# A change to a kernel

A Trainium2 kernel in raw Bass. Each change is traced through the code before it is run; then its result is given, and at the end why.

## The inputs

From the reference program:

~~~python
D_MODEL = 2048
BATCH = 1
SEQ = 256
DEPTH = 1
S5_WIDTH = D_MODEL // 2
S5_GROUP = 16
S5_GROUPS = S5_WIDTH // S5_GROUP
S5_STATE = 64
S5_DT_MIN = 0.001
S5_DT_MAX = 0.1
DN_HEADS = 8
DN_DK = 128
DN_DV = 128
DN_QK_WIDTH = DN_HEADS * DN_DK
DN_V_WIDTH = DN_HEADS * DN_DV
DN_CONV = 4
DN_CHUNK = 64
DN_DT_MIN = 0.001
DN_DT_MAX = 0.1
FFN_DIM = 5632
FFN_CONV = 3
NORM_EPS = 1e-6
OFF_U = S5_WIDTH
OFF_QKV = OFF_U + 2 * DN_QK_WIDTH + DN_V_WIDTH
OFF_Z = OFF_QKV + DN_V_WIDTH
OFF_BETA = OFF_Z + DN_HEADS
OFF_ALPHA = OFF_BETA + DN_HEADS
OFF_GS = OFF_ALPHA + D_MODEL
N_IN = OFF_GS + D_MODEL
SPLITS = [OFF_U, OFF_QKV, OFF_Z, OFF_BETA, OFF_ALPHA, OFF_GS]
GRID_W = 64
CTX_LEN = 256
D_MIX = D_MODEL
D_ATTN = D_MIX // 2
D_RWKV = D_MIX - D_ATTN
HEAD_DIM = 64
N_HEADS_A = D_ATTN // HEAD_DIM
N_KV_HEADS = 4
GQA_GROUP = N_HEADS_A // N_KV_HEADS
WINDOW = 128
BLOCK = 128
BAND = BLOCK + 2 * WINDOW
ROPE_BASE = 10000.0
RWKV_HEAD = 64
N_HEADS_R = D_RWKV // RWKV_HEAD
def setup_inputs(seed=0):
    out = dict(first_inputs(seed))
    for name, value in second_inputs(seed + 1).items():
        if name != "x":
            out[name + "_2"] = value
    return out
def setup_inputs(seed=0):
    import zlib
    import numpy as np
    out = dict(_drawn_inputs(seed))
    spreads = {}
    factors = {'mix_norm_w': 4.271,
     's5_log_dt': 38.352,
     's5_a_re': 64.0,
     's5_a_im': 38.128,
     's5_b_re': 52.584,
     's5_b_im': 54.912,
     's5_c_re': 53.32,
     's5_c_im': 53.736,
     'dn_norm_w': 8.0,
     'ffn_norm_w': 3.855,
     'final_norm_w': 2.742,
     'ada_b_2': 2.781,
     'norm1_g_2': 5.249,
     'norm2_g_2': 26.113,
     'attn_sink_2': 8.0,
     'w_up_2': 13.557,
     'k_k_2': 200.0,
     'k_a_2': 5.173,
     'lnx_g_2': 172.43,
     'lnx_b_2': 200.0,
     'w0_2': 3.664}
    for name, (base, spread) in spreads.items():
        noise = np.random.default_rng([zlib.crc32(name.encode()), seed]).standard_normal(out[name].shape)
        drawn = base * np.exp(spread * noise) if base else spread * noise
        out[name] = jnp.asarray(drawn.astype(out[name].dtype))
    for name, factor in factors.items():
        out[name] = (out[name] * factor).astype(out[name].dtype)
    return out
~~~

## The kernel

This version passes the check below. Parts that the changes do not touch are left out, as marked.

~~~python
import concourse.bass as bass
from concourse import mybir
from contextlib import ExitStack
import numpy as np
F32 = mybir.dt.float32
F32R = mybir.dt.float32r
U32 = mybir.dt.uint32
ALU = mybir.AluOpType
ACT = mybir.ActivationFunctionType
AX = mybir.AxisListType
ds = bass.ds
P = 128
T = 256
# ... lines 14 to 20 left out
C = 64
# ... lines 22 to 28 left out
DECAY = float(np.float32(np.exp(-0.5)))
# ... lines 30 to 33 left out
    def did(self, name):
        assert self.names[self.k % len(self.names)] == name, (self.names[self.k % len(self.names)], name)
        self.k += 1
        return self.sem
    def at(self, i, name):
        return self.sem, i * len(self.names) + (self.names.index(name) + 1)
    def before(self, i, bodies=1):
# ... lines 41 to 65 left out
def program(nc, d):
    ctx = ExitStack()
    with ctx:
        base = (nc.sbuf_base + 63) // 64 * 64
        def sb(name, shape, offset, dt=F32):
            return nc.alloc_sbuf_tensor_at(name, [P] + list(shape), dt, offset=base + int(offset * KB))
# ... lines 72 to 83 left out
        var = sb("var", [T], 85.5)
# ... lines 85 to 91 left out
        H0, A0, TMP = 87.75, 119.75, 191.75
# ... lines 93 to 160 left out
        pa = [ctx.enter_context(nc.psum_tensor(f"pa{n}", [P, 512], F32)) for n in range(4)]
# ... lines 162 to 169 left out
        nv = steps("nv", "var rec h0 h1 h2 h")
# ... lines 171 to 197 left out
        def products(pe, rnd, k, tiles, bank, act_hi, act_lo, first, last, turn=None):
# ... lines 199 to 209 left out
        def project(pe, phase, rounds, act_hi, act_lo, k_tiles, r_off=0, t_off=0, split=None):
            per = 8 if k_tiles == 8 else 4
            with pe.Fori(0, rounds) as i:
                rnd = i + (ROUND0[phase] + r_off)
                for k in range(8):
                    o = k if k_tiles == 8 else k // 2
                    half = 0 if k_tiles == 8 else k % 2
# ... lines 217 to 244 left out
        def norm_dve(dve, n, w, out, x=x):
# ... lines 246 to 251 left out
            for t in range(KD):
                last = dve.scalar_tensor_tensor(out[:, t, :], x[:, t, :], w(t), rstd[:], ALU.mult, ALU.mult)
                if t % 4 == 3:
                    last.then_inc(nv.did(("h0", "h1", "h2", "h")[t // 4]), 1)
        def split_act(act, m, out_hi, n, shift=None):
            for q in range(4):
# ... lines 258 to 261 left out
                else:
                    for t in range(4 * q, 4 * q + 4):
                        last = act.activation(out_hi[:, t, :], hf[:, t, :], ACT.Identity, bias=shift(t))
                    last.then_inc(sa.did(f"hi{q}"), 1)
        def split_dve(dve, m, out_lo, out_hi, shift=None):
            for q in range(4):
                s = slice(4 * q, 4 * q + 4)
                dve.wait_ge(*sa.at(m, f"hi{q}"))
                if shift is None:
                    last = dve.tensor_tensor(out_lo[:, s, :], hf[:, s, :], out_hi[:, s, :].bitcast(F32), ALU.subtract)
                else:
                    for t in range(4 * q, 4 * q + 4):
                        last = dve.scalar_tensor_tensor(out_lo[:, t, :], hf[:, t, :], shift(t),
# ... lines 275 to 326 left out
        def load_ada(sp):
            def load(block, c, slot):
                sp.dma_start(ada_slots[slot], d["ada"][ds(block * 4 + c, 1)].rearrange("a p w -> p (a w)"))\
                  .then_inc(ada_landed[slot], 16)
# ... lines 331 to 455 left out
        def s5_dve(dve):
# ... lines 457 to 466 left out
            with dve.Fori(0, 8) as i:
                turns(i, 0)
                dve.wait_ge(s5_ct_in, i * 16 + 16)
                for q in range(4):
# ... lines 471 to 474 left out
                    re, im = s_ct[:, q, 0, :], s_ct[:, q, 1, :]
# ... lines 476 to 580 left out
        def rows_dve(dve, link):
# ... lines 582 to 589 left out
            for c in range(NCH):
                last = dve.tensor_tensor_scan(d_rows[H8, 0, c * C:c * C + C], ones[H8, 0:C],
# ... lines 592 to 658 left out
        def narrow(bank, first=0):
            return bank[:, first:first + 4 * C].rearrange("p (m s) -> p m s", m=4)
        def all4(mask):
            return k_masks[:, mask:mask + 1, :].broadcast_to([P, 4, C])
# ... lines 663 to 725 left out
        def dn_act(act):
            with act.Fori(0, 4) as i:
# ... lines 728 to 736 left out
                for a in range(2):
                    for t in range(2):
                        m = a * 2 + t
                        last = act.activation(d_bv[:, m, :], pa[3][:, m * P:m * P + P], ACT.Copy,
                                              scale=d_cols[:, t, 1, ds(i * 2 + a, 1)])
# ... lines 742 to 753 left out
        def dn_dve(dve):
            def b2(n):
                return pa[n][:].rearrange("p (a t) -> p a t", a=2)
            with dve.Fori(0, 4) as i:
                dve.wait_ge(*dnv.before(i))
                for a in range(2):
                    last = dve.tensor_scalar(d_sel[H8, a], d_rows[H8], ident[H8, ds(i * 2 + a, 1)], None, ALU.mult)
                last.then_inc(dnv.did("sel"), 1)
                dve.wait_ge(*dnp.at(i, "gc"))
                for a in range(2):
                    for t in range(2):
                        last = dve.tensor_scalar(d_e1[:, 2 * a + t, :], pa[0][:, a * T + t * P:a * T + t * P + P],
# ... lines 766 to 777 left out
                for a in range(2):
                    for t in range(2):
                        m = a * 2 + t
                        last = dve.tensor_scalar(d_kd[:, m, :], pa[3][:, m * P:m * P + P],
# ... lines 782 to 787 left out
                dve.tensor_tensor(i_a[:], b4(0), i_a[:], ALU.mult).then_inc(dnv.did("at"), 1)
# ... lines 789 to 796 left out
                for c in range(NCH):
# ... lines 798 to 800 left out
                    bv = d_bv[r].rearrange("p (a t) n -> p a t n", a=2)[:, :, t, :]
# ... lines 802 to 804 left out
                    for a in range(2):
                        last = dve.scalar_tensor_tensor(d_s[:, a, :], d_s[:, a, :], d_el[:, a, c:c + 1],
                                                        pa[3][:, a * P:a * P + P], ALU.mult, ALU.add)
                    last.then_inc(dnv.did(f"st{c}"), 1)
                dve.wait_ge(*dnp.at(i, "sum"))
                dve.tensor_scalar(d_kg[:], b2(0), 1.0 / P, EPS, ALU.mult, ALU.add).then_inc(dnv.did("var"), 1)
# ... lines 811 to 818 left out
        def dn_pe(pe):
# ... lines 820 to 824 left out
            with pe.Fori(0, 4) as i:
# ... lines 826 to 843 left out
                pe.wait_ge(*dna.at(i, "bv"))
# ... lines 845 to 871 left out
        T2 = 2 * T
        zkv = sb("zkv", [16, T2], A0 + 32)
        zk, zv = zkv[:, 0:8, :], zkv[:, 8:16, :]
        zl = sb("zl", [2, T2], A0 + 64)
        kv = sb("kv", [4, T2], A0 + 68)
        zg = sb("zg", [2, T], A0 + 76)
# ... lines 878 to 887 left out
        t_band = sb("t_band", [2, T2], H0 + 16.5)
        t_pt = sb("t_pt", [4, 4, P], H0 + 20.5)
        t_dg = sb("t_dg", [4, P], H0 + 28.5)
        t_st = sb("t_st", [4, 4], H0 + 30.5)
        def pair(name, shape, offset, size):
            return [sb(f"{name}{e}", shape, offset + e * size) for e in range(2)]
# ... lines 894 to 922 stand in the diff
            return range(NCH) if e == 0 else range(NCH - 1, -1, -1)
        xc_in = sem("xc_in")
        att_in, rwk_in = sem("att_in"), sem("rwk_in")
        k_up_in, k_gate_in = sem("k_up_in"), sem("k_gate_in")
        rop = steps("rope_pe", "rot")
        rov = steps("rope_dve", "sin cos add")
        vtp, vta = sem("att_v_pe"), sem("att_v_act")
        ata = steps("att_act", "q p0 p1 p2 p3 e t0 t1 t2 t3 o")
# ... lines 931 to 937 stand in the diff
                for n in per_chunk(s, x == "l" and s == NCH - 1, x == "c" and s == 0):
                    out += [n.format(e=e, s=s) if "{e}" in n else n.format(s=s) for e in range(2)]
            return " ".join(first + out)
        def lat(x, names):
            return names if x == "l" else ""
        pre_p = {x: steps(f"pre_p_{x}", "s0 s1 a0 a1 vt bk0 bk1 hd im0 im1 nt0 nt1 hv nv0 nv1 "
                          + lat(x, "bh ab0 ab1 kh ak0 ak1 ") + "sum " + lat(x, "bonus")) for x in "cl"}
        pre_a = {x: steps(f"pre_a_{x}", "s0 s1 a0 a1 vt gi0 gp0 g0 bk0 gi1 gp1 g1 bk1 nv0 nv1 sqrt") for x in "cl"}
# ... lines 946 to 951 left out
        ch_a = {x: steps(f"ch_a_{x}", by_chunk([], lambda s, end, zero: ["u{e}_{s}"], x)) for x in "cl"}
        ch_v = {x: steps(f"ch_v_{x}", " ".join(
            ("" if x == "c" and s == 0 else f"ur0_{s} ur1_{s} ")
            + ("" if x == "l" and s == NCH - 1 else "sa0_0 sa1_0" if x == "c" and s == 0
               else f"sa0_{s} sa1_{s} sb0_{s} sb1_{s}") for s in range(NCH))) for x in "cl"}
        po_p, po_a, po_v = steps("po_p", "mean gate var"), steps("po_a", "y0 gt sq sqrt"), \
            steps("po_v", "y1 yc eps rec n1 n2 add out")
        k0a, k0v, k0p = steps("k0_act", "sqrt"), steps("k0_dve", "kq sq eps rec kk"), steps("k0_pe", "sum")
# ... lines 960 to 967 stand in the diff
            def piece(rnd, k, o, half, wide, turn):
                tiles = [(s, half * 8 + s) for s in range(8)]
                if not wide:
                    return products(pe, rnd, k, tiles, o % 4, h_hi, h_lo, half == 0, half == 1, turn)
                if turn is not None:
# ... lines 973 to 1017 left out
                dve.tensor_tensor(tile(j), tile(j), t_rot[:], ALU.add).then_inc(rov.did("add"), 1)
# ... lines 1019 to 1073 left out
        def att_dve(dve, g):
            with dve.Fori(0, 4) as i:
# ... lines 1076 to 1082 left out
                for n in range(4):
                    dve.wait_ge(*atv.at(b, f"s{n}"))
                    dve.tensor_reduce(t_st[:, 0, n:n + 1], t_s[:, n, :], AX.X, ALU.max).then_inc(atv.did(f"m{n}"), 1)
# ... lines 1086 to 1089 left out
                dve.tensor_tensor(st[3], sink, st[0], ALU.subtract).then_inc(atv.did("d"), 1)
# ... lines 1091 to 1098 left out
        def ffn_up_act(act, phase, f, round_act):
            def body(i, rnd, k):
# ... lines 1101 to 1108 left out
                if k % 4 == 3:
                    act.wait_ge(ff_prod, j + (KF * f + 1))
                    settle(act)
                    act.activation(f_hi[:, ds(j, 1), :], conv_v[:], ACT.Copy).then_inc(ff_hi, 1)
            round_act(act, phase, 22, body)
        def ffn_up_dve(dve, phase, f, round_dve, conv):
            def body(i, rnd, k):
# ... lines 1116 to 1121 left out
                if k % 4 == 3:
# ... lines 1123 to 1135 left out
                    dve.tensor_tensor(f_lo[:, ds(j, 1), :], conv_v[:], f_hi[:, ds(j, 1), :].bitcast(F32),
                                      ALU.subtract).then_inc(ff_lo, 1)
# ... lines 1138 to 1166 left out
        def half(a):
            return slice(64 * a, 64 * a + 64)
        def off(x):
            return 0 if x == "c" else T
        def rk_pool(pool):
            def load(j, n, landed):
                pool.dma_start(k_w[:, n:n + 2], d["rk_w"][ds(j, 1), :, n:n + 2, :].rearrange("a p n c -> p (a n) c"))\
                    .then_inc(landed, 16)
            load(0, 0, k_up_in)
            load(0, 2, k_gate_in)
            with pool.Fori(1, 8) as j:
                pool.wait_ge(*pre_p["l"].at(j - 1, "a1"))
                settle(pool)
                load(j, 0, k_up_in)
                pool.wait_ge(*po_p.at(j - 1, "gate"))
                settle(pool)
                load(j, 2, k_gate_in)
        def woven(**streams):
            for turn in PERIOD:
                stream = streams.get(turn)
# ... lines 1187 to 1212 stand in the diff
            elif not first_unit(j, x):
                pe.wait_ge(*pre_v["l"].at(j - 1, "kk"))
            settle(pe)
            for n, name in enumerate("sa"):
                for e in range(2):
                    pe.matmul(I[e][:, n * T:n * T + T], k_w[half(e), n, :], zl[half(e), n, H], start=True, stop=True)\
# ... lines 1219 to 1224 stand in the diff
            yield
            for e in range(2):
# ... lines 1227 to 1232 stand in the diff
                        mm = pe.transpose(I[3 - e][:, o:o + P], src[e][:, n * P:n * P + P], ident[:])
# ... lines 1234 to 1241 stand in the diff
                    for r in range(2):
                        mm = []
                        for e in range(2):
                            a = e ^ swap
                            o = (2 * a + n) * C
                            mm.append(pe.matmul(bank[e][half(r), o:o + C], here(w[e], a, n, r), here(m[e], a, n, r),
                                                start=True, stop=True))
                return mm
            pe.wait_ge(*V.at(j, "ah1"))
            pe.wait_ge(*A.at(j, "a1"))
            heads(0, I[0:2], (k_bh[0], k_ah[1]), (k_ah[0], k_bh[1]))
            pe.wait_ge(*A.at(j, "bk1"))
            heads(0, I[2:4], k_kh, k_ah)[1].then_inc(Q.did("hd"), 1)
            yield
            pe.wait_ge(*Q.at(j, "hd"))
            for e, mm in enumerate(heads(1, I[0:2], (k_bh[0], k_ah[1]), (k_ah[0], k_bh[1]))):
                mm.then_inc(Q.did(f"im{e}"), 1)
# ... lines 1259 to 1261 left out
            pe.wait_ge(*V.at(j, "nt1"))
            for swap in range(2):
                if swap:
                    pe.wait_ge(*Q.at(j, "hv"))
                settle(pe)
                for a in range(2):
                    for n in range(2):
                        mm = []
# ... lines 1270 to 1276 stand in the diff
                mm[e].then_inc(Q.did(f"nv{e}"), 1)
            if x == "l":
                pe.wait_ge(*V.at(j, "rh1"))
                heads(0, I[0:2], k_bh, k_rh)[1].then_inc(Q.did("bh"), 1)
                pe.wait_ge(*Q.at(j, "bh"))
                for e, mm in enumerate(heads(1, I[0:2], k_bh, k_rh)):
                    mm.then_inc(Q.did(f"ab{e}"), 1)
            yield
            if x == "l":
                pe.wait_ge(*V.at(j, "ab1"))
                heads(0, I[0:2], k_kh, k_rh)[1].then_inc(Q.did("kh"), 1)
                pe.wait_ge(*Q.at(j, "kh"))
                for e, mm in enumerate(heads(1, I[0:2], k_kh, k_rh)):
                    mm.then_inc(Q.did(f"ak{e}"), 1)
            pe.wait_ge(*V.at(j, "sq"))
            pe.wait_ge(*A.at(j, "nv0"))
            pe.matmul(I[2][:, 0:T], k_bd[:], k_nrm[:], start=True, stop=True).then_inc(Q.did("sum"), 1)
            if x == "l":
                pe.wait_ge(*A.at(j, "nv1"))
# ... lines 1296 to 1304 stand in the diff
                    settle(act)
                    act.activation(out[e][:], I[e][:, n * T:n * T + T], ACT.Sigmoid,
                                   bias=par[:, ds(j + (COL[col] + 8 * e), 1)]).then_inc(A.did(f"{'sa'[n]}{e}"), 1)
            yield
            act.wait_ge(*Q.at(j, "vt"))
            act.activation(k_vt[:, B], two(I[2]), ACT.Copy).then_inc(A.did("vt"), 1)
            for e in range(2):
# ... lines 1312 to 1318 stand in the diff
                   .then_inc(A.did(f"bk{e}"), 1)
            yield
            yield
# ... lines 1322 to 1335 stand in the diff
            def signal(ins, name):
                ins.then_inc(V.did(name), 1)
            def scale(name, e=0):
                return par[:, ds(j + (COL[name] + 8 * e), 1)]
            def tile(v, h=H):
                return v[:, ds(j, 1), h].rearrange("p a t -> p (a t)")
            zr_j = tile(zr, slice(0, T))
            signal(dve.tensor_copy(k_vs[:], tile(zv)), "vs")
            yield
            for e in range(2):
                dve.wait_ge(*A.at(j, f"s{e}"))
                s, b = (k_s[e][:], k_cs[e][:]) if e == 0 else (k_s[e][:, ::-1], k_cs[e][:, ::-1])
                then(dve.tensor_tensor_scan(b, k_rst[:], s, 0.0, ALU.mult, ALU.add), f"cs{e}")
                signal(dve.tensor_tensor(k_gp[e][:], k_cs[e][:], k_s[e][:], ALU.subtract), f"sm{e}")
                dve.wait_ge(*A.at(j, f"a{e}"))
                then(dve.tensor_scalar(k_kd[e][:], k_a[e][:], 1.0, scale("k_a"), ALU.subtract, ALU.mult), f"t{e}")
                then(dve.scalar_tensor_tensor(k_kd[e][:], k_kd[e][:], 1.0, tile(zk), ALU.add, ALU.mult), f"kd{e}")
                then(dve.tensor_tensor(k_bh[e][:], k_kk[:, H], k_a[e][:], ALU.mult), f"b0{e}")
                dve.wait_ge(*A.at(j, f"gi{e}"))
# ... lines 1355 to 1361 stand in the diff
                yield
# ... lines 1363 to 1369 stand in the diff
                other, raw_k, kk_col = cols_of("l"), tile(zk, cols_of("l")), scale("k_k")
            else:
                other = cols_of("c")
                raw_k = zkv[:, ds(j + 1, 1), other].rearrange("p a t -> p (a t)")
                kk_col = par[:, ds(j + (COL["k_k"] + 1), 1)]
            then(dve.tensor_scalar(k_kk[:, other], raw_k, kk_col, None, ALU.mult), "kq")
            signal(dve.tensor_tensor(k_nrm[:], k_kk[:, other], k_kk[:, other], ALU.mult), "sq")
            yield
            yield
# ... lines 1379 to 1385 stand in the diff
                signal(dve.tensor_tensor(k_nt[e][:], narrow(I[2 + e]), all4(m), ALU.mult), f"nt{e}")
            yield
            if x == "l":
# ... lines 1389 to 1406 stand in the diff
            signal(dve.tensor_tensor(k_kk[:, other], k_kk[:, other], k_nrm[:], ALU.mult), "kk")
            yield
        def inverse_pe(pe, j, x):
            yield
            pe.wait_ge(j_done[1][1], inv_no(j, x) * 17 + 3)
# ... lines 1412 to 1419 left out
        def inverse_dve(dve, j, x):
            dve.wait_ge(*pre_v[x].at(j, "im1"))
            inv_first_dve(dve, inv_no(j, x), jinv[x])
            yield
            for l in range(1, 6):
                inv_mask_dve(dve, inv_no(j, x), jinv[x], l)
# ... lines 1426 to 1433 stand in the diff
                    for e in range(2):
# ... lines 1435 to 1446 stand in the diff
                    c = order(e)[s]
                    r, n = half(c % 2), c // 2
                    if zero:
                        pe.wait_ge(*pre_a[x].at(j, f"nv{e}"))
                    else:
# ... lines 1452 to 1458 stand in the diff
                yield
# ... lines 1460 to 1481 stand in the diff
                    r = half(order(e)[s] % 2)
                    act.wait_ge(*ch_p[x].at(j, f"u{e}_{s}"))
# ... lines 1484 to 1491 stand in the diff
                    for e in range(2):
                        c = order(e)[s]
# ... lines 1494 to 1500 stand in the diff
                for e in range(2):
# ... lines 1502 to 1509 stand in the diff
                       .then_inc(V.did(f"sa{e}_{s}"), 1)
                for e in range(2):
# ... lines 1512 to 1542 stand in the diff
            yield
# ... lines 1544 to 1550 stand in the diff
            def scale(name):
                return par[:, ds(j + COL[name], 1)]
            dve.wait_ge(*po_a.at(j, "y0"))
            dve.wait_ge(*ch_p["l"].at(j, f"d1_{NCH - 1}"))
            dve.tensor_tensor(k_y[:], X[1][:, T:T2], k_y[:], ALU.add).then_inc(po_v.did("y1"), 1)
# ... lines 1556 to 1572 stand in the diff
            yield
        def first_keys_dve(dve):
            dve.tensor_scalar(k_kk[:, 0:T], zk[:, 0, 0:T], pcol("k_k"), None, ALU.mult).then_inc(k0v.did("kq"), 1)
            dve.wait_ge(*k0v.at(0, "kq"))
            dve.tensor_tensor(k_nrm[:], k_kk[:, 0:T], k_kk[:, 0:T], ALU.mult).then_inc(k0v.did("sq"), 1)
            dve.wait_ge(*k0p.at(0, "sum"))
            dve.tensor_scalar(k_nrm[:], pa[2][:, 0:T], 1e-12, None, ALU.max).then_inc(k0v.did("eps"), 1)
            dve.wait_ge(*k0a.at(0, "sqrt"))
            dve.reciprocal(k_nrm[:], k_nrm[:]).then_inc(k0v.did("rec"), 1)
            dve.wait_ge(*k0v.at(0, "rec"))
            dve.tensor_tensor(k_kk[:, 0:T], k_kk[:, 0:T], k_nrm[:], ALU.mult).then_inc(k0v.did("kk"), 1)
# ... lines 1584 to 1590 left out
        def after_rwkv(sp):
            sp.wait_ge(*po_v.before(8))
        def block2_sp(sp):
# ... lines 1594 to 1597 left out
            sp.wait_ge(*nv.at(6, "h"))
            sp.dma_start(d["out"], x[:]).then_inc(out_done, 16)
            sp.wait_ge(out_done, 16)
        def block2_pool(pool):
            pool.wait_ge(*nv.at(2, "h"))
# ... lines 1603 to 1611 left out
        def block2_act(act, round_act):
            act.wait_ge(*nv.at(2, "h"))
# ... lines 1614 to 1619 left out
            def on_kv(i, rnd, k):
                if k % 2:
                    act.wait_ge(used, rnd * 8 + k + 1)
                    settle(act)
                    act.activation(kv[:, ds(k // 2, 1), :], po[k // 2][:], ACT.Copy).then_inc(free[k // 2], 1)
# ... lines 1625 to 1640 left out
            act.activation(zg[:, 0, :], zg[:, 0, :], ACT.Sigmoid).then_inc(low_a, 1)
            act.activation(zg[:, 1, :], zg[:, 1, :], ACT.Sigmoid).then_inc(low_a, 1)
            act.wait_ge(*k0v.at(0, "eps"))
            act.activation(k_nrm[:], k_nrm[:], ACT.Sqrt).then_inc(k0a.did("sqrt"), 1)
            rk_act(act)
            act.wait_ge(*po_v.before(8))
            for n, src in enumerate((q, zr)):
                for m in range(2):
                    s = slice(8 * n + 4 * m, 8 * n + 4 * m + 4)
                    act.activation(o_hi[:, s, :], src[:, 4 * m:4 * m + 4, :], ACT.Copy).then_inc(sa.did(f"hi{2 * n + m}"), 1)
# ... lines 1651 to 1888 left out
        def _(dve):
# ... lines 1890 to 1907 left out
            def conv(dve, out, bank, w, taps, at):
                src = po[bank]
                ins = dve.tensor_scalar(out, src[:, 0:T], w(taps - 1), None, ALU.mult)
                for n, j in enumerate(range(taps - 2, -1, -1)):
# ... lines 1912 to 1914 left out
                    ins = dve.scalar_tensor_tensor(out[:, s:T], src[:, 0:T - s], w(j), out[:, s:T],
# ... lines 1916 to 2033 left out
    before = same & (t[:, None] < t[None, :])
# ... lines 2035 to 2039 left out
def layout(i):
# ... lines 2041 to 2044 left out
    ab = w_in[:, 5120:5136]
    two = np.arange(16)
# ... lines 2047 to 2136 left out
def constants2(out):
# ... lines 2138 to 2147 left out
    out["k_rst"] = np.tile((np.arange(T) % C != 0).astype(np.float32), (P, 1))
# ... lines 2149 to 2166 left out
~~~

## The check

Each version is built for the chip and then run in the instruction-level simulator with its race detector on. The run must end, and the outputs must be finite and agree with the reference within bounds. A version can fail by a data race, a semaphore race, a deadlock, NaN or inf, wrong values, a read of memory that it has not written, or a refusal by the build. The simulator fills memory that was never written with NaN and refuses most reads of bytes that still belong to an earlier tile.

## Change 1, to the kernel above

~~~diff
--- before.py
+++ after.py
@@ -894,29 +894,29 @@
         R2, R3, R4, RAW = A0 + 16, A0 + 68, A0 + 78.25, 32
         k_s, k_a, k_kd = pair("k_s", [T], H0, 1), pair("k_a", [T], H0 + 2, 1), pair("k_kd", [T], H0 + 4, 1)
         k_cs, k_gi, k_gp = pair("k_cs", [T], H0 + 6, 1), pair("k_gi", [T], H0 + 8, 1), pair("k_gp", [T], H0 + 10, 1)
-        j_a, j_p = pair("j_a", [4, C], H0 + 12, 1), pair("j_p", [4, C], H0 + 14, 1)
-        j_work, k_nt = pair("j_work", [4, C], H0 + 16, 1), pair("k_nt", [4, C], H0 + 18, 1)
+        k_nt = pair("k_nt", [4, C], H0 + 8, 1)
+        k_x, k_bo = k_s[0], k_a[0]
+        k_bh, k_kh = pair("k_bh", [T], H0 + 12, 1), pair("k_kh", [T], H0 + 14, 1)
+        j_a = {x: pair(f"j_a_{x}", [4, C], H0 + 16 + 2 * n, 1) for n, x in enumerate("cl")}
         j_inv = {x: pair(f"j_inv_{x}", [4, C], H0 + 20 + 2 * n, 1) for n, x in enumerate("cl")}
-        k_nv = {x: pair(f"k_nv_{x}", [2, P], H0 + 24 + 2 * n, 1) for n, x in enumerate("cl")}
-        k_bh, k_kh = pair("k_bh", [T], H0 + 28, 1), pair("k_kh", [T], H0 + 30, 1)
-        k_ah = pair("k_ah", [T2], R2, 2)
-        k_rh = pair("k_rh", [T], R2 + 4, 1)
-        k_g = pair("k_g", [T2], R2 + 6, 2)
-        k_kk = sb("k_kk", [T2], R2 + 10)
-        k_vt = sb("k_vt", [4, P], R2 + 12)
-        k_y = sb("k_y", [T], R2 + 14)
-        k_ln = sb("k_ln", [T], R2 + 15)
+        j_p, j_work = pair("j_p", [4, C], 76, 1), pair("j_work", [4, C], 78, 1)
+        k_ah, k_g = pair("k_ah", [4, T], H0 + 24, 4), pair("k_g", [4, T], R2, 4)
+        k_vt = sb("k_vt", [8, P], R2 + 8)
+        k_rh = pair("k_rh", [2, T], R2 + 12, 2)
+        k_bk = pair("k_bk", [2, 8, P], RAW, 8)
+        k_nv = pair("k_nv", [4, 2, P], 16, 4)
+        k_ab, k_ak = pair("k_ab", [2, 4, C], 24, 2), pair("k_ak", [2, 4, C], 60, 2)
         k_masks = sb("k_masks", [11, C], R3)
-        k_bd = sb("k_bd", [P], R3 + 5)
-        k_w = sb("k_w", [4, P], R3 + 5.5)
-        k_rst = sb("k_rst", [T], R4)
-        k_nrm, k_gt, k_bv, k_bo, k_x = (sb(n, [T], R4 + 1 + o)
-                                        for o, n in enumerate(("k_nrm", "k_gt", "k_bv", "k_bo", "k_x")))
-        k_ur, k_u, k_st = (pair(n, [P], R4 + o, 0.5) for n, o in (("k_ur", 6), ("k_u", 7), ("k_st", 8)))
-        k_S = pair("k_S", [P], 84.5, 0.5)
-        k_vs = sb("k_vs", [T], 85.5)
-        k_bk = pair("k_bk", [2, 4, P], RAW, 4)
-        k_ab, k_ak = pair("k_ab", [4, C], RAW + 8, 1), pair("k_ak", [4, C], RAW + 10, 1)
+        k_bd = sb("k_bd", [P], R3 + 2.75)
+        k_w = sb("k_w", [4, P], R3 + 3.25)
+        k_vs = sb("k_vs", [T], R3 + 5.25)
+        k_st = pair("k_st", [P], R3 + 6.25, 0.5)
+        k_rst, k_nrm, k_gt = (sb(n, [T], R4 + o) for o, n in enumerate(("k_rst", "k_nrm", "k_gt")))
+        k_bv = sb("k_bv", [2, T], R4 + 3)
+        k_y, k_ln = sb("k_y", [T], R4 + 5), sb("k_ln", [T], R4 + 6)
+        k_kk = sb("k_kk", [T2], R4 + 7)
+        k_u = [sb("k_u0", [P], R3 + 7.25), sb("k_u1", [P], R4 + 9)]
+        k_S, k_ur = pair("k_S", [P], 84.5, 0.5), pair("k_ur", [P], 85.5, 0.5)
         o_hi = sb("o_hi", [KD, T], H0, F32R)
         o_lo = sb("o_lo", [KD, T], H0 + 16, F32R)
         def order(e):
@@ -931,7 +931,7 @@
         atv = steps("att_dve", "s0 s1 s2 s3 m0 m1 m2 m3 c n d den r g0 g1 g2 g3")
         atp = steps("att_pe", "s0 s1 s2 s3 t0 t1 t2 t3 o")
         low_a = sem("low_act")
-        PERIOD = "V C V C C V C V C C V C V C C V C V C P C V P O V P O V P O P O P O P P P".split()
+        PERIOD = ("O C V C P O V C V C O P V C O C V P V C C P V O C P V C P V C P V C P V C P").split()
         def by_chunk(first, per_chunk, x):
             out = []
             for s in range(NCH):
@@ -960,8 +960,8 @@
         X, I, inv_bank = (pa[2], po[2]), (pa[0], po[0], pa[1], po[1]), (pa[3], po[3])
         j_half = sem("jinv_half")
         j_done = [(sem(f"jinv_pe{e}"), sem(f"jinv_dve{e}")) for e in range(2)]
-        jinv = {x: [j_done[0] + ((j_a[0][:], j_work[0][:], j_inv[x][0][:], j_p[0][:]), (inv_bank[0], inv_bank[0]), "tt"),
-                    j_done[1] + ((j_a[1][:], j_inv[x][1][:], j_work[1][:], j_p[1][:]), (inv_bank[1], inv_bank[1]), "t")] for x in "cl"}
+        jinv = {x: [j_done[0] + ((j_a[x][0][:], j_work[0][:], j_inv[x][0][:], j_p[0][:]), (inv_bank[0], inv_bank[0]), "tt"),
+                    j_done[1] + ((j_a[x][1][:], j_inv[x][1][:], j_work[1][:], j_p[1][:]), (inv_bank[1], inv_bank[1]), "t")] for x in "cl"}
         def mix_scales(dve, link, row, scale, g):
             link(dve.scalar_tensor_tensor(nscale[:, row, :], scale, 1.0, pcol(g, 0, KD), ALU.add, ALU.mult))
         def project2(pe):
@@ -1187,26 +1187,32 @@
                 if stream is not None:
                     next(stream, None)
         def phases(eng, prep, inverse, chunk, post):
-            woven(P=prep(eng, 0, "c"))
-            woven(V=inverse(eng, 0, "c"), P=prep(eng, 0, "l"))
-            with eng.Fori(0, 7) as j:
-                woven(C=chunk(eng, j, "c"), V=inverse(eng, j, "l"), P=prep(eng, j + 1, "c"))
-                woven(C=chunk(eng, j, "l"), V=inverse(eng, j + 1, "c"), P=prep(eng, j + 1, "l"), O=post(eng, j))
-            woven(C=chunk(eng, 7, "c"), V=inverse(eng, 7, "l"))
-            woven(C=chunk(eng, 7, "l"), O=post(eng, 7))
+            def tile(j, q, behind=True):
+                woven(C=chunk(eng, j, "c", q), V=inverse(eng, j, "l"), P=prep(eng, j + 1, "c", 1 - q),
+                      O=post(eng, j - 1, 1 - q) if behind else None)
+                woven(C=chunk(eng, j, "l", q), V=inverse(eng, j + 1, "c"), P=prep(eng, j + 1, "l", 1 - q))
+            woven(P=prep(eng, 0, "c", 0))
+            woven(V=inverse(eng, 0, "c"), P=prep(eng, 0, "l", 0))
+            tile(0, 0, False)
+            with eng.Fori(0, 3) as i:
+                tile(i * 2 + 1, 1)
+                tile(i * 2 + 2, 0)
+            woven(C=chunk(eng, 7, "c", 1), V=inverse(eng, 7, "l"), O=post(eng, 6, 0))
+            woven(C=chunk(eng, 7, "l", 1))
+            woven(O=post(eng, 7, 1))
+        def slot(x, q):
+            return 2 * q + (x == "l")
         def inv_no(j, x):
             return j * 2 + (x == "l")
         def cols_of(x):
             return slice(off(x), off(x) + T)
-        def blocks_of(x):
-            return slice(2 * (x == "l"), 2 * (x == "l") + 2)
         def two(bank, first=0):
             return bank[:, first:first + T].rearrange("p (n c) -> p n c", n=2)
         def first_unit(j, x):
             return isinstance(j, int) and j == 0 and x == "c"
-        def prep_pe(pe, j, x):
+        def prep_pe(pe, j, x, q):
             A, V, Q = pre_a[x], pre_v[x], pre_p[x]
-            H = cols_of(x)
+            H, U = cols_of(x), slot(x, q)
             pe.wait_ge(k_up_in, j * 16 + 16)
             if x == "l":
                 pe.wait_ge(*pre_v["c"].at(j, "kk"))
@@ -1219,6 +1225,9 @@
                       .then_inc(Q.did(f"{name}{e}"), 1)
             yield
             pe.wait_ge(*V.at(j, "vs"))
+            behind = x == "c" and not (isinstance(j, int) and j < 2)
+            if behind:
+                pe.wait_ge(*po_a.at(j - 2, "gt"))
             for n in range(2):
                 mm = pe.transpose(I[2][:, n * P:n * P + P], k_vs[:, n * P:n * P + P], ident[:])
             mm.then_inc(Q.did("vt"), 1)
@@ -1227,6 +1236,8 @@
                 pe.wait_ge(*V.at(j, f"kh{e}"))
                 if e:
                     pe.wait_ge(*A.at(j, "vt"))
+                elif behind:
+                    pe.wait_ge(*po_v.at(j - 2, "eps"))
                 for m, src in enumerate((k_bh, k_kh)):
                     for n in range(2):
                         o = (2 * m + n) * P
@@ -1234,8 +1245,10 @@
                 mm.then_inc(Q.did(f"bk{e}"), 1)
                 yield
             def here(v, a, n, r):
-                o = n * P + r * C + (off(x) if any(v is w for w in k_ah) else 0)
-                return v[half(a), o:o + C]
+                o = n * P + r * C
+                if any(v is w for w in k_ah):
+                    return v[half(a), U, o:o + C]
+                return v[half(a), q, o:o + C] if any(v is w for w in k_rh) else v[half(a), o:o + C]
             def heads(swap, bank, w, m):
                 settle(pe)
                 for n in range(2):
@@ -1270,7 +1283,7 @@
                         for e in range(2):
                             r, o = half(e ^ swap), n * P + 64 * a
                             mm.append(pe.matmul(I[2 + e][r, o:o + 64], k_nt[e][r, 2 * a + n, :],
-                                                k_vt[r, n + (2 if x == "l" else 0), half(a)], start=True, stop=True))
+                                                k_vt[r, 2 * U + n, half(a)], start=True, stop=True))
                 if swap == 0:
                     mm[1].then_inc(Q.did("hv"), 1)
             for e in range(2):
@@ -1296,9 +1309,10 @@
                 pe.matmul(I[3][:, 0:T], k_bd[:], k_bo[:], start=True, stop=True).then_inc(Q.did("bonus"), 1)
             yield
             yield
-        def prep_act(act, j, x):
+        def prep_act(act, j, x, q):
             A, V, Q = pre_a[x], pre_v[x], pre_p[x]
-            H, B = cols_of(x), blocks_of(x)
+            U = slot(x, q)
+            B = slice(2 * U, 2 * U + 2)
             for n, (out, col) in enumerate(((k_s, "w0"), (k_a, "a0"))):
                 for e in range(2):
                     act.wait_ge(*Q.at(j, f"a{e}"))
@@ -1312,7 +1326,7 @@
                 act.wait_ge(*V.at(j, f"sm{e}"))
                 act.activation(k_gi[e][:], k_cs[e][:], ACT.Exp, scale=DECAY).then_inc(A.did(f"gi{e}"), 1)
                 act.activation(k_gp[e][:], k_gp[e][:], ACT.Exp, scale=-DECAY).then_inc(A.did(f"gp{e}"), 1)
-                act.activation(k_g[e][:, H], k_cs[e][:], ACT.Exp, scale=-DECAY).then_inc(A.did(f"g{e}"), 1)
+                act.activation(k_g[e][:, U], k_cs[e][:], ACT.Exp, scale=-DECAY).then_inc(A.did(f"g{e}"), 1)
                 yield
                 act.wait_ge(*Q.at(j, f"bk{e}"))
                 act.activation(k_bk[e][:, :, B], I[3 - e][:].rearrange("p (m n c) -> p m n c", m=2, n=2), ACT.Copy)\
@@ -1322,14 +1336,14 @@
             yield
             for e in range(2):
                 act.wait_ge(*Q.at(j, f"nv{e}"))
-                act.activation(k_nv[x][e][:], two(I[2 + e]), ACT.Copy).then_inc(A.did(f"nv{e}"), 1)
+                act.activation(k_nv[e][:, U], two(I[2 + e]), ACT.Copy).then_inc(A.did(f"nv{e}"), 1)
             yield
             act.wait_ge(*V.at(j, "eps"))
             act.activation(k_nrm[:], k_nrm[:], ACT.Sqrt).then_inc(A.did("sqrt"), 1)
             yield
-        def prep_dve(dve, j, x):
+        def prep_dve(dve, j, x, q):
             A, V, Q = pre_a[x], pre_v[x], pre_p[x]
-            H = cols_of(x)
+            H, U = cols_of(x), slot(x, q)
             def then(ins, name):
                 ins.then_inc(V.did(name), 1)
                 dve.wait_ge(*V.at(j, name))
@@ -1355,7 +1369,7 @@
                 signal(dve.tensor_tensor(k_bh[e][:], k_bh[e][:], k_gi[e][:], ALU.mult), f"b1{e}")
                 signal(dve.tensor_tensor(k_kh[e][:], k_kd[e][:], k_gi[e][:], ALU.mult), f"kh{e}")
                 dve.wait_ge(*A.at(j, f"gp{e}"))
-                signal(dve.tensor_tensor(k_ah[e][:, H], k_kk[:, H], k_gp[e][:], ALU.mult), f"ah{e}")
+                signal(dve.tensor_tensor(k_ah[e][:, U], k_kk[:, H], k_gp[e][:], ALU.mult), f"ah{e}")
                 if x == "l":
                     bo = k_bo if e == 0 else k_x
                     signal(dve.scalar_tensor_tensor(bo[:], k_kd[e][:], scale("r_k"), zr_j, ALU.mult, ALU.mult), f"bo{e}")
@@ -1363,7 +1377,7 @@
             if x == "l":
                 for e in range(2):
                     dve.wait_ge(*A.at(j, f"g{e}"))
-                    signal(dve.tensor_tensor(k_rh[e][:], zr_j, k_g[e][:, H], ALU.mult), f"rh{e}")
+                    signal(dve.tensor_tensor(k_rh[e][:, q], zr_j, k_g[e][:, U], ALU.mult), f"rh{e}")
                 dve.wait_ge(*V.at(j, "bo1"))
                 signal(dve.tensor_tensor(k_bo[:], k_bo[:], k_x[:], ALU.add), "bo2")
             if x == "c":
@@ -1379,7 +1393,7 @@
             dve.wait_ge(*A.at(j, "g1"))
             for e in range(2):
                 dve.wait_ge(*Q.at(j, f"im{e}"))
-                signal(dve.tensor_tensor(j_a[e][:], narrow(I[e]), all4(6), ALU.mult), f"im{e}")
+                signal(dve.tensor_tensor(j_a[x][e][:], narrow(I[e]), all4(6), ALU.mult), f"im{e}")
             for e in range(2):
                 m = 6 + 2 * e
                 dve.wait_ge(*Q.at(j, f"nt{e}"))
@@ -1389,18 +1403,18 @@
                 for e in range(2):
                     m = 7 + 2 * e
                     dve.wait_ge(*Q.at(j, f"ab{e}"))
-                    signal(dve.tensor_tensor(k_ab[e][:], narrow(I[e]), all4(m), ALU.mult), f"ab{e}")
+                    signal(dve.tensor_tensor(k_ab[e][:, q], narrow(I[e]), all4(m), ALU.mult), f"ab{e}")
             yield
             if x == "l":
                 for e in range(2):
                     m = 7 + 2 * e
                     dve.wait_ge(*Q.at(j, f"ak{e}"))
-                    signal(dve.tensor_tensor(k_ak[e][:], narrow(I[e]), all4(m), ALU.mult), f"ak{e}")
+                    signal(dve.tensor_tensor(k_ak[e][:, q], narrow(I[e]), all4(m), ALU.mult), f"ak{e}")
             dve.wait_ge(*Q.at(j, "sum"))
             signal(dve.tensor_scalar(k_nrm[:], I[2][:, 0:T], 1e-12, None, ALU.max), "eps")
             if x == "l":
                 dve.wait_ge(*Q.at(j, "bonus"))
-                signal(dve.tensor_tensor(k_bv[:], I[3][:, 0:T], tile(zv), ALU.mult), "bv")
+                signal(dve.tensor_tensor(k_bv[:, q], I[3][:, 0:T], tile(zv), ALU.mult), "bv")
             yield
             dve.wait_ge(*A.at(j, "sqrt"))
             then(dve.reciprocal(k_nrm[:], k_nrm[:]), "rec")
@@ -1426,8 +1440,9 @@
                 yield
                 inv_sum_dve(dve, inv_no(j, x), jinv[x], l)
                 yield
-        def chunk_pe(pe, j, x):
+        def chunk_pe(pe, j, x, q):
             A, V, Q = ch_a[x], ch_v[x], ch_p[x]
+            U = slot(x, q)
             for s in range(NCH):
                 zero, end = x == "c" and s == 0, x == "l" and s == NCH - 1
                 if s == 0:
@@ -1435,12 +1450,14 @@
                         pe.wait_ge(j_done[e][1], inv_no(j, x) * 17 + 17)
                     if x == "l":
                         pe.wait_ge(*ch_v["c"].at(j, f"sb1_{NCH - 1}"))
+                    elif not isinstance(j, int) or j > 0:
+                        pe.wait_ge(*po_v.at(j - 1, "y1"))
                 if not zero:
                     for e in range(2):
                         c = order(e)[s]
                         if s:
                             pe.wait_ge(*V.at(j, "sa1_0" if x == "c" and s == 1 else f"sb{e}_{s - 1}"))
-                        pe.matmul(X[e][half(c % 2), 0:P], k_ah[e][:, off(x) + c * C:off(x) + c * C + C], k_S[e][:],
+                        pe.matmul(X[e][half(c % 2), 0:P], k_ah[e][:, U, c * C:c * C + C], k_S[e][:],
                                   start=True, stop=True).then_inc(Q.did(f"ks{e}_{s}"), 1)
                 yield
                 for e in range(2):
@@ -1452,7 +1469,7 @@
                         pe.wait_ge(*V.at(j, f"ur{e}_{s}"))
                     settle(pe)
                     for a in range(2):
-                        rhs = k_nv[x][e][r, n, half(a)] if zero else k_ur[e][r, half(a)]
+                        rhs = k_nv[e][r, U, n, half(a)] if zero else k_ur[e][r, half(a)]
                         mm = pe.matmul(X[e][r, P + 64 * a:P + 64 * a + 64], j_inv[x][e][r, 2 * a + n, :], rhs,
                                        start=True, stop=True)
                     mm.then_inc(Q.did(f"u{e}_{s}"), 1)
@@ -1460,22 +1477,22 @@
                 for e in range(2):
                     c = order(e)[s]
                     r, n = half(c % 2), c // 2
-                    blk = n + (2 if x == "l" else 0)
+                    blk = 2 * U + n
                     pe.wait_ge(*A.at(j, f"u{e}_{s}"))
                     if not end:
                         pe.matmul(X[e][:, 0:P], k_bk[e][r, 0, blk, :], k_u[e][r], start=True, stop=False)
                         mm = pe.matmul(X[e][:, 0:P], k_bk[e][r, 1, blk, :], k_vt[r, blk, :], start=False, stop=True)
                     if x == "l":
                         o = slice(T + c * C, T + c * C + C)
-                        pe.matmul(X[e][:, o], k_S[e][:], k_rh[e][:, c * C:c * C + C], start=True, stop=False)
+                        pe.matmul(X[e][:, o], k_S[e][:], k_rh[e][:, q, c * C:c * C + C], start=True, stop=False)
                         for a in range(2):
-                            pe.matmul(X[e][half(a), o], k_u[e][r, half(a)], k_ab[e][r, 2 * a + n, :],
+                            pe.matmul(X[e][half(a), o], k_u[e][r, half(a)], k_ab[e][r, q, 2 * a + n, :],
                                       start=False, stop=False)
-                            mm = pe.matmul(X[e][half(a), o], k_vt[r, blk, half(a)], k_ak[e][r, 2 * a + n, :],
+                            mm = pe.matmul(X[e][half(a), o], k_vt[r, blk, half(a)], k_ak[e][r, q, 2 * a + n, :],
                                            start=False, stop=True)
                     mm.then_inc(Q.did(f"d{e}_{s}"), 1)
                 yield
-        def chunk_act(act, j, x):
+        def chunk_act(act, j, x, q):
             for s in range(NCH):
                 yield
                 for e in range(2):
@@ -1484,8 +1501,9 @@
                     act.activation(k_u[e][r], X[e][r, P:2 * P], ACT.Copy).then_inc(ch_a[x].did(f"u{e}_{s}"), 1)
                 yield
                 yield
-        def chunk_dve(dve, j, x):
+        def chunk_dve(dve, j, x, q):
             V, Q = ch_v[x], ch_p[x]
+            U = slot(x, q)
             for s in range(NCH):
                 zero, end = x == "c" and s == 0, x == "l" and s == NCH - 1
                 if not zero:
@@ -1494,7 +1512,7 @@
                         r, n = half(c % 2), c // 2
                         dve.wait_ge(*Q.at(j, f"ks{e}_{s}"))
                         dve.wait_ge(*pre_a[x].at(j, f"nv{e}"))
-                        dve.tensor_tensor(k_ur[e][r], k_nv[x][e][r, n, :], X[e][r, 0:P], ALU.subtract)\
+                        dve.tensor_tensor(k_ur[e][r], k_nv[e][r, U, n, :], X[e][r, 0:P], ALU.subtract)\
                            .then_inc(V.did(f"ur{e}_{s}"), 1)
                 yield
                 yield
@@ -1502,8 +1520,8 @@
                     if end:
                         continue
                     c = order(e)[s]
-                    last = off(x) + c * C + (C - 1 if e == 0 else 0)
-                    g = k_g[e][:, last:last + 1]
+                    last = c * C + (C - 1 if e == 0 else 0)
+                    g = k_g[e][:, U, last:last + 1]
                     dve.wait_ge(*Q.at(j, f"d{e}_{s}"))
                     out = k_S if zero else k_st
                     dve.scalar_tensor_tensor(out[e][:], X[e][:, 0:P], g, k_bd[:], ALU.mult, ALU.mult)\
@@ -1512,31 +1530,31 @@
                     if end or zero:
                         continue
                     c = order(e)[s]
-                    last = off(x) + c * C + (C - 1 if e == 0 else 0)
-                    g = k_g[e][:, last:last + 1]
+                    last = c * C + (C - 1 if e == 0 else 0)
+                    g = k_g[e][:, U, last:last + 1]
                     dve.wait_ge(*V.at(j, f"sa{e}_{s}"))
                     dve.scalar_tensor_tensor(k_S[e][:], k_S[e][:], g, k_st[e][:], ALU.mult, ALU.add)\
                        .then_inc(V.did(f"sb{e}_{s}"), 1)
                 yield
-        def post_pe(pe, j):
+        def post_pe(pe, j, q):
             yield
             pe.wait_ge(*po_v.at(j, "y1"))
             settle(pe)
-            pe.matmul(X[0][:, 0:T], k_bd[:], k_y[:], start=True, stop=True).then_inc(po_p.did("mean"), 1)
+            pe.matmul(I[3][:, 0:T], k_bd[:], k_y[:], start=True, stop=True).then_inc(po_p.did("mean"), 1)
             pe.wait_ge(k_gate_in, j * 16 + 16)
-            pe.matmul(X[1][:, 0:T], k_w[:, 2, :], zg[:, 0, :], start=True, stop=False)
-            pe.matmul(X[1][:, 0:T], k_w[0:32, 3, :], zg[0:32, 1, :], start=False, stop=True)\
+            pe.matmul(I[2][:, 0:T], k_w[:, 2, :], zg[:, 0, :], start=True, stop=False)
+            pe.matmul(I[2][:, 0:T], k_w[0:32, 3, :], zg[0:32, 1, :], start=False, stop=True)\
               .then_inc(po_p.did("gate"), 1)
             yield
             pe.wait_ge(*po_a.at(j, "sq"))
-            pe.matmul(X[0][:, 0:T], k_bd[:], k_ln[:], start=True, stop=True).then_inc(po_p.did("var"), 1)
-            yield
-        def post_act(act, j):
+            pe.matmul(I[3][:, 0:T], k_bd[:], k_ln[:], start=True, stop=True).then_inc(po_p.did("var"), 1)
+            yield
+        def post_act(act, j, q):
             act.wait_ge(*ch_p["l"].at(j, f"d0_{NCH - 1}"))
             act.activation(k_y[:], X[0][:, T:T2], ACT.Copy).then_inc(po_a.did("y0"), 1)
             yield
             act.wait_ge(*po_p.at(j, "gate"))
-            act.activation(k_gt[:], X[1][:, 0:T], ACT.Copy).then_inc(po_a.did("gt"), 1)
+            act.activation(k_gt[:], I[2][:, 0:T], ACT.Copy).then_inc(po_a.did("gt"), 1)
             yield
             act.wait_ge(*po_v.at(j, "yc"))
             act.activation(k_ln[:], k_y[:], ACT.Square).then_inc(po_a.did("sq"), 1)
@@ -1544,7 +1562,7 @@
             act.wait_ge(*po_v.at(j, "eps"))
             act.activation(k_ln[:], k_ln[:], ACT.Sqrt).then_inc(po_a.did("sqrt"), 1)
             yield
-        def post_dve(dve, j):
+        def post_dve(dve, j, q):
             def then(ins, name):
                 ins.then_inc(po_v.did(name), 1)
                 dve.wait_ge(*po_v.at(j, name))
@@ -1556,17 +1574,17 @@
             yield
             dve.wait_ge(*po_p.at(j, "mean"))
             dve.wait_ge(*po_v.at(j, "y1"))
-            dve.scalar_tensor_tensor(k_y[:], X[0][:, 0:T], -1.0 / 64, k_y[:], ALU.mult, ALU.add).then_inc(po_v.did("yc"), 1)
+            dve.scalar_tensor_tensor(k_y[:], I[3][:, 0:T], -1.0 / 64, k_y[:], ALU.mult, ALU.add).then_inc(po_v.did("yc"), 1)
             yield
             dve.wait_ge(*po_p.at(j, "var"))
-            dve.tensor_scalar(k_ln[:], X[0][:, 0:T], 1.0 / 64, 64e-5, ALU.mult, ALU.add).then_inc(po_v.did("eps"), 1)
+            dve.tensor_scalar(k_ln[:], I[3][:, 0:T], 1.0 / 64, 64e-5, ALU.mult, ALU.add).then_inc(po_v.did("eps"), 1)
             yield
             dve.wait_ge(*po_a.at(j, "sqrt"))
             then(dve.reciprocal(k_ln[:], k_ln[:]), "rec")
             then(dve.tensor_tensor(k_y[:], k_y[:], k_ln[:], ALU.mult), "n1")
             yield
             then(dve.tensor_scalar(k_y[:], k_y[:], scale("lnx_g"), scale("lnx_b"), ALU.mult, ALU.add), "n2")
-            then(dve.tensor_tensor(k_y[:], k_y[:], k_bv[:], ALU.add), "add")
+            then(dve.tensor_tensor(k_y[:], k_y[:], k_bv[:, q], ALU.add), "add")
             zr_j = zr[:, ds(j, 1), :].rearrange("p a t -> p (a t)")
             dve.wait_ge(*po_a.at(j, "gt"))
             dve.tensor_tensor(zr_j, k_gt[:], k_y[:], ALU.mult).then_inc(po_v.did("out"), 1)
~~~

### Trace

1. The diff, hunk by hunk.
- Allocation: k_nt moves onto k_gi's bytes. k_x and k_bo become k_s[0] and k_a[0]. j_a splits by x. k_ah, k_g, k_vt, k_bk and k_nv get four tile slots, and k_rh, k_ab, k_ak and k_bv get two. Other names move.
- PERIOD: new turn order.
- jinv: takes j_a[x].
- phases: `tile(j, q)`. Post of j-1 now runs beside chunk j "c" and prep j+1 "c". It formerly ran as post j beside chunk j "l" and prep j+1 "l".
- prep_pe/act/dve: slot indices U and q, plus waits on po_a "gt" and po_v "eps" of j-2.
- chunk_*: slot indices, plus a wait on po_v "y1" of j-1.
- post_*: mean, var and gate move from X[0] and X[1] to I[3] and I[2]. k_bv is indexed by q.
- rk_pool, the producer of k_up_in and k_gate_in, is not touched.

2. Space.
R2 = A0+16. k_g takes 8 KiB, k_vt 4 and k_rh 4, ending at A0+32 where zkv begins.
R3: masks 2.75, k_bd to 3.25, k_w to 5.25, k_vs to 6.25, k_st to 7.25, k_u0 to 7.75. This is below zg at +8.
H0: the k_ah pair is 24 to 32, ending at A0.
R4 = 198, and k_u1 ends at 207.5 KiB = 212480 bytes. Against 208 KiB = 212992, 512 bytes remain for `base`, whose value is not printed.
The owners of 16..32, 60..64 and 76..80 stand in omitted lines.

3. Do the new aliases collide?
k_nt[e] is written after "kh{e}" has read k_gi[e]. The next ACT write of k_gi follows ACT's own wait on Q "nv{e}", so PE has read k_nt by then.
k_bo over k_a[0] is written after "t0" and "b00" on the same DVE queue. The next ACT write of k_a sits behind PE's wait on `pre_v["l"].at(j - 1, "kk")`, which follows "bv" and so "bonus".
k_x over k_s[0] is written at e = 1, after "cs0" and "sm0". These close.

4. Do slots meet?
In tile(1, 1), the chunk reads U = 2 and 3, prep(2, ·, 0) writes U = 0 and 1, and post(0, 0) reads k_bv[:, 0]. prep(2,"l",0) writes k_bv[:, 0] in the second woven call, after post(0)'s "add" on the DVE queue.
The largest slice is slice(6, 8) of eight blocks. Shapes agree.

5. Turn counts.
New PERIOD by position: O at 1, 6, 11, 15, 24. P at 5, 12, 18, 22, 26, 29, 32, 35, 38. C has thirteen turns, V eleven.
chunk needs twelve and inverse eleven. post_dve has five segments, and P keeps its former nine turns. No segment is lost.

6. Banks I[2] and I[3] between post and prep.
In tile(j), PE's O turn at 6 writes "mean" and "gate", and the turn at 11 writes "var". The P turn at 12 writes "vt" into I[2] behind po_a "gt" of j-2 and "bk0" into I[3] behind po_v "eps" of j-2, where this j is the tile's j+1. The index names the same post.
"var" replaces "mean" behind "sq", which itself waits for "yc". Before "mean", the wait on "y1" places DVE past its earlier bank reads. The banks are ordered.

7. X between post and chunk.
chunk_pe "c" waits on po_v "y1" of j-1 before its first X write, and "y1" waits for "y0". DVE issues "y1" at turn 1, ahead of its chunk work. PE's turn 1 of post is a bare `yield`, so nothing blocks there.

8. Who feeds PE's first P turn?
prep_pe opens with `pe.wait_ge(k_up_in, j * 16 + 16)`. Only rk_pool raises this semaphore, and its lines are printed in full.
Outside the loop: `load(0, 0, k_up_in)`, giving 16.
Trip j = 1: wait for pre_p["l"] "a1" of 0, load(1, 0), giving 32. Then `pool.wait_ge(*po_p.at(j - 1, "gate"))`, i.e. "gate" of post 0, value 0*3+2 = 2. Then load(1, 2).
Trip j = 2: wait for "a1" of 1, then load(2, 0), giving 48.
Load 2 of the up weights therefore lies behind "gate" of post 0 on one in-order queue.

9. Where does PE issue "gate" of post 0?
tile(0, 0, False) passes O = None. Its preps of j = 1 wait for 32, which pool reaches without any gate. That tile runs through, and pool then stops at "gate" of 0 with po_p at 0.

10. First loop trip, i = 0: tile(1, 1) has P = prep(2, "c", 0) and O = post(0, 0). PE's order by position:
- 1, O: bare yield.
- 2, C: waits po_v "y1" of 0, which DVE supplies, then "ks".
- 3, V: bare yield.
- 4, C: "u" matmuls.
- 5, P: prep's first segment, wait k_up_in >= 2*16+16 = 48.
- 6, O: "mean", then "gate".
k_up_in stands at 32, and the third load needs pool past po_p >= 2. po_p reaches 2 only at PE's turn 6, behind turn 5 in PE's own stream. PE waits for pool and pool waits for PE.

11. Can anything break the cycle?
`woven` calls `next(stream, None)` strictly in PERIOD's order, so the O turn at 6 cannot pass the P turn at 5. The waits are instructions in one PE stream.
`load(j, 2, k_gate_in)` raises another semaphore. po_p's only increments are in post_pe, and its "mean" and "gate" come after that first yield. In the old schedule post(0) shared a woven call with prep(1, "l") and was complete before prep(2, "c"), so pool could always advance. No printed line supplies that now.

12. Is a later tile different?
With j = 3 the same relation holds: prep(4) needs up load 4, which sits behind "gate" of 2, issued one PE turn later. The first occurrence already stops everything: DVE and ACT wait on prep's "s" and "a" matmuls or post's "mean".

13. Weighing.
The cycle between k_up_in and po_p "gate" involves no timing and should occur on every schedule. The omitted owners of 16..32, 60..64 and 76..80 and the 512 spare bytes are only possible troubles. Banks, slots and aliases close on printed lines. The forecast is a stop in the first loop trip, with PE held at k_up_in >= 48 and pool held at po_p >= 2.

Verdict before the run: it deadlocks (chance of passing: 3 in 100).

### Result

The version deadlocked.

~~~text
DeadlockException: Deadlock detected!
simulate(): machine quiescent with 5 timeline(s) still parked — deadlock:
  Core 0: PE waits for PL, PL waits for PE.
  The program has branches, so an instruction said to be still to come may never run.
  Core 0: PE is stuck at I-18677 (FusedRegOps, just before kernel.py:1224): k_up_in (Sem173) is 32 and must be >= 48. PL I-1092 (DMACopy, kernel.py:1173) adds 16 on each pass of its loop, and PL is stuck in that loop at I-1098.
  Core 0: PL is stuck at I-1098 (EventSemaphore, just before kernel.py:1173): po_p (Sem195) is 0 and must be >= 2. PE I-14485 (Matmult, kernel.py:1543) would add 1, but comes 7 instructions after I-18677, where PE is stuck; 11 more instructions would add to it.
  Core 0: ACT is stuck at I-3043 (EventSemaphore, just before kernel.py:1320): pre_p_c (Sem183) is 32 and must be >= 35. PE I-14479 (Matmult, kernel.py:1224) would add 1, but comes 2 instructions after I-18677, where PE is stuck; 31 more instructions would add to it.
  Core 0: SP is stuck at I-789 (EventSemaphore, just before kernel.py:183): po_v (Sem197) is 1 and must be >= 64. DVE I-7635 (TensorTensor, kernel.py:1573) adds 1 on each pass of its loop, and DVE is stuck in that loop at I-18567; 31 more instructions would add to it.
  Core 0: DVE is stuck at I-18567 (FusedRegOps, just before kernel.py:1577): po_p (Sem195) is 0 and must be >= 1. PE I-14485 (Matmult, kernel.py:1543) would add 1, but comes 7 instructions after I-18677, where PE is stuck; 11 more instructions would add to it.
~~~

## Trying a fix

Steps 8 to 10 found this: PE holds at k_up_in 32 of 48, PL at po_p 0 of 2. A repair can issue up load j + 1 before waiting for "gate" of j - 1. Reordering rk_pool supplies that and leaves the new PERIOD intact.

~~~diff
--- before.py
+++ after.py
@@ -1175,11 +1175,17 @@
             load(0, 0, k_up_in)
             load(0, 2, k_gate_in)
-            with pool.Fori(1, 8) as j:
-                pool.wait_ge(*pre_p["l"].at(j - 1, "a1"))
+            pool.wait_ge(*pre_p["l"].at(0, "a1"))
+            settle(pool)
+            load(1, 0, k_up_in)
+            with pool.Fori(1, 7) as j:
+                pool.wait_ge(*pre_p["l"].at(j, "a1"))
                 settle(pool)
-                load(j, 0, k_up_in)
+                load(j + 1, 0, k_up_in)
                 pool.wait_ge(*po_p.at(j - 1, "gate"))
                 settle(pool)
                 load(j, 2, k_gate_in)
+            pool.wait_ge(*po_p.at(6, "gate"))
+            settle(pool)
+            load(7, 2, k_gate_in)
         def woven(**streams):
             for turn in PERIOD:
~~~

Up load j + 1 now needs only "a1" of j and "gate" of j - 2, both issued by PE in earlier tiles. Gate load j still follows "gate" of j - 1 and precedes post j. Each semaphore still receives eight loads, and each overwrite of k_w follows its last read. The remaining risk is a race or stop in the overlap of post and prep, which the first run never reached; the printed waits appear to order it. Chance of passing: 84 in 100.

The patched version passed the check.

The run confirms the reordered `rk_pool`: the loop trips and the final post complete in the simulator; the patched version was not run on a chip. It cures the fault and keeps the new PERIOD and the slots. For j from 1 to 6, gate load j now also queues behind up load j + 1. Another place to mend is PERIOD, with the O turn at 6 put before the P turn at 5; no run tested that.

## Why change 1 failed

The deciding rule comes from the code and the message: an instruction behind a parked wait in its own stream cannot satisfy that wait, not even through another queue. In the passing kernel post j-1 ended in the woven call before prep j+1 "c", so pool could always pass the gate wait in time. A chip would be harmed too (not run): the hang page of the Trainium skill lists unsatisfiable semaphore waits as a cause of hangs.

The trace in hindsight. The forecast was right, and steps 8 to 10 name the exact pair and values. These details are false.

Step 10, position 2: "waits po_v "y1" of 0, which DVE supplies, then "ks"". For x = "c" and s = 0, `zero` is true, so `if not zero` skips the "ks" matmul; PE only waits there.

Step 6: "The P turn at 12 writes "vt" into I[2] behind po_a "gt" of j-2 and "bk0" into I[3]". A `yield` stands between "vt" and the loop that writes "bk0", so "bk0" comes at the P turn at 18. The wait on po_v "eps" still stands before it.

Step 2 is loose rather than false. `k_nv` fills 16 to 24 and `k_ab` 24 to 28, so the new use in 16..32 ends at 28; the step also leaves out `k_bk`, now 32 to 48.

Step 2 rests on omitted owners. The first result shows that the build accepted the space, but it left aliases and banks after the stop unsettled. The patched version passed the simulator with the same allocations.

To carry over. When one stage of a woven schedule is moved later, list every queue outside the weave whose loads wait on that stage. Check that no load sits behind that wait if the stage cannot be reached without it, whether through an earlier turn of the same engine or through a wait on another engine.
